# A change to a kernel

A Trainium2 kernel in raw Bass for eight cores. Each change is traced through the code before it is run; then its result is given, and at the end why.

## The inputs

From the reference program:

~~~python
D_MODEL = 1024
BATCH = 4
SEQ = 4096
DEPTH = 1
GLA_HEADS = 4
GLA_DK = D_MODEL // 2
GLA_DV = D_MODEL
GLA_HEAD_K = GLA_DK // GLA_HEADS
GLA_HEAD_V = GLA_DV // GLA_HEADS
GATE_RANK = 16
GATE_TAU = 16.0
CHUNK = 64
CONV_WIDTH = D_MODEL
CONV_K = 3
D_FF = 4 * D_MODEL
EPS = 1e-6
N_MOD = 6
SPLITS = [GLA_DK, GLA_DK, GLA_DV, GLA_DV, GATE_RANK,
          CONV_WIDTH, CONV_WIDTH, CONV_WIDTH, D_MODEL, D_MODEL]
IN_WIDTH = sum(SPLITS)
SPLIT_IDX = [int(s) for s in np.cumsum(SPLITS)[:-1]]
kernel_name = "hybrid_gla_shortconv_adaln_block"
def setup_inputs(seed: int = 0) -> dict:
    key = jax.random.key(seed)
    ks = jax.random.split(key, 20)
    L, D = DEPTH, D_MODEL
    nrm = lambda k, shape, s: jax.random.normal(k, shape, jnp.float32) * s
    return {
        "x": jax.random.normal(ks[0], (BATCH, SEQ, D), jnp.float32),
        "c": jax.random.normal(ks[1], (BATCH, D), jnp.float32),
        "w_ada": nrm(ks[2], (L, D, N_MOD * D), 0.2 * D ** -0.5),
        "b_ada": nrm(ks[3], (L, N_MOD * D), 0.02),
        "norm1_w": 1.0 + nrm(ks[4], (L, D), 0.02),
        "w_in": nrm(ks[5], (L, D, IN_WIDTH), D ** -0.5),
        "w_gate_up": nrm(ks[6], (L, GATE_RANK, GLA_DK), GATE_RANK ** -0.5),
        "b_gate": nrm(ks[7], (L, GLA_DK), 0.02),
        "gla_norm_w": 1.0 + nrm(ks[8], (L, GLA_HEAD_V), 0.02),
        "conv_w": nrm(ks[9], (L, CONV_K, CONV_WIDTH), CONV_K ** -0.5),
        "w_proj_a": nrm(ks[10], (L, GLA_DV, D), GLA_DV ** -0.5),
        "w_proj_b": nrm(ks[11], (L, CONV_WIDTH, D), CONV_WIDTH ** -0.5),
        "w_out": nrm(ks[12], (L, D, D), D ** -0.5),
        "norm2_w": 1.0 + nrm(ks[13], (L, D), 0.02),
        "w_mlp1": nrm(ks[14], (L, D, D_FF), D ** -0.5),
        "w_mlp2": nrm(ks[15], (L, D_FF, D), D_FF ** -0.5),
        "final_norm_w": 1.0 + nrm(ks[16], (D,), 0.02),
    }
~~~

## The kernel

This version passes the check below. Parts that the changes do not touch are left out, as marked.

~~~python
import numpy as np
from contextlib import ExitStack
import concourse.bass as bass
import concourse.mybir as mybir
from concourse.bass_utils import run_bass_kernel_spmd
F32 = mybir.dt.float32
BF16 = mybir.dt.bfloat16
AF = mybir.ActivationFunctionType
ALU = mybir.AluOpType
D = 1024
SUBS = (17, 15)
NTMP = 6
# ... lines 13 to 24 left out
class Prog:
# ... lines 26 to 35 left out
    def op(self, eng, fn, reads=(), writes=(), dma=None, cost=0.2):
        if isinstance(eng, str):
            eng, fn, cost = (eng,), (fn,), (cost,)
        self.ops.append((eng, fn, list(reads), list(writes), dma, cost))
    def schedule(self, sizes):
# ... lines 41 to 44 left out
        users, first = {}, [[] for _ in range(n)]
        touch = [[] for _ in range(n)]
        for i, (eng, fn, reads, writes, dma, cost) in enumerate(self.ops):
            for k in reads:
                if k in last_w:
                    preds[i].add(last_w[k])
                readers.setdefault(k, []).append(i)
# ... lines 52 to 57 left out
            for k in dict.fromkeys(reads + writes):
                if k[0] in sizes:
                    if k not in users:
                        users[k] = 0
                        first[i].append(k)
                    users[k] += 1
                    touch[i].append(k)
            if dma is not None:
# ... lines 66 to 69 left out
        for i in range(n):
            for p in preds[i]:
                succ[p].append(i)
# ... lines 73 to 80 left out
        def fit(i, oldest):
            t, got = 0.0, []
            for k in first[i]:
# ... lines 84 to 86 left out
                av = [b for b in range(0, len(fr) - w + 1, w) if all(fr[b + d] is not None for d in range(w))
# ... lines 88 to 92 left out
                got.append((kind, b, w))
            return t, got
        while len(order) < n:
            best = None
            for e in self.ENGS:
                cand = None
                for j, i in enumerate(todo[e][:WINDOW[e]]):
# ... lines 100 to 102 left out
                    if first[i]:
                        t, got = fit(i, j == 0)
                        if got is None:
# ... lines 106 to 113 left out
                    if cand is None or key < cand[0]:
                        cand = (key, st, i, e, got)
                if cand is not None and (best is None or cand[1] < best[1]):
                    best = cand
            if best is None:
# ... lines 119 to 126 left out
            idle = 0.0 if dma is not None else st - free[e]
            order.append((i, engs.index(e), idle))
            cost = cost[engs.index(e)]
            if dma is not None:
# ... lines 131 to 151 left out
            for j in succ[i]:
                left[j] -= 1
                if dma is not None and self.ops[j][4] == dma and not (set(self.ops[j][2] + self.ops[j][3]) & set(writes)):
# ... lines 155 to 169 left out
    def emit(self, eng, fn, reads, writes, dma):
        deps = []
        is_dma = dma is not None
        for k in reads:
            ev = self.last_w.get(k)
            if ev is not None:
                deps.append(ev)
        for k in writes:
            ev = self.last_w.get(k)
            if ev is not None and (is_dma or ev.dma or ev.eng != eng or eng != "pe"):
                deps.append(ev)
            for ev in self.readers.get(k, ()):
                if is_dma or ev.dma or ev.eng != eng or eng != "pe":
                    deps.append(ev)
# ... lines 184 to 192 left out
        if fn is None:
            self.streams[eng].append((list(waits.items()), None, None, 0))
# ... lines 195 to 208 left out
        for k in reads:
            self.readers.setdefault(k, []).append(ev)
# ... lines 211 to 213 left out
        self.streams[eng].append((list(waits.items()), fn, sem, amt))
# ... lines 215 to 224 left out
    def k(self, *spans):
        out = []
        for a, n in (spans or ((0, self.n),)):
            lo, hi = self.off + a * self.es, self.off + (a + n) * self.es
            out += [("S", i) for i in range(lo // BLK, (hi + BLK - 1) // BLK)]
        return out
# ... lines 231 to 233 left out
def tiles(widths, prev):
    out, s0 = [], 0
    for i, n in enumerate(widths):
        out.append(Tile(i, s0, n, prev))
        s0 += n
    return out
# ... lines 240 to 257 left out
def build_nc():
    nc = bass.Bass("TRN2", target_bir_lowering=False)
    def din(name, shape):
        return nc.dram_tensor(name, shape, F32, kind="ExternalInput").ap()
    x_cur = din("x_cur", [SUBS[0], 128, D])
    x_prev = din("x_prev", [SUBS[0], 128, D])
    W = {
        "ada": din("w_ada", [12, 128, 4096]), "k": din("w_k", [1, 128, 4096]),
        "q": din("w_q", [1, 128, 4096]), "v": din("w_v", [2, 128, 4096]),
        "g": din("w_g", [2, 128, 4096]), "c": din("w_conv", [8, 128, 3072]),
        "m": din("w_merge", [8, 128, 4096]), "o": din("w_o", [2, 128, 4096]),
        "w1": din("w1", [8, 128, 4096]), "w2": din("w2", [8, 128, 4096]),
    }
    wlr_d = din("w_lr", [128, 128])
    consts_d = din("consts", [128, NCONST])
    fnwb_d = din("fnw_b", [128, D])
    bgb_d = din("bgate_b", [128, 2 * D])
    wga_d = din("w_gate", [16, 512])
    half_d = nc.dram_tensor("half", [1, 1], mybir.dt.int32, kind="ExternalInput").ap()
    out_d = nc.dram_tensor("out", [SUBS[0] * 128, D], F32, kind="ExternalOutput").ap()
    with ExitStack() as es:
        def sb(name, shape, dt):
            return es.enter_context(nc.sbuf_tensor(name, shape, dt))
        wlr = sb("wlr", [128, 8, 128], BF16)
        wg6 = sb("wg6", [128, 512], BF16)
        cmask = sb("cmask", [128, 128], BF16)
        smask = sb("smask", [128, 512], BF16)
        hTh = sb("hTh", [128, 8, 2], BF16)
        cst = sb("cst", [128, NCONST], F32)
        ident = sb("ident", [128, 128], BF16)
        ce = sb("ce", [128, 8], F32)
        cact = sb("cact", [128, 8], F32)
        cact_bf = sb("cact_bf", [128, 8], BF16)
        sh_bf = sb("sh_bf", [128, 8], BF16)
        modT = sb("modT", [128, 32], F32)
        a1T = sb("a1T", [128, 8], F32)
        a2T = sb("a2T", [128, 8], F32)
        ss = sb("ss", [128, 4], F32)
        lnv = sb("lnv", [128, 4], F32)
        rstd = sb("rstd", [128, 4], F32)
        sso = sb("sso", [128, 16], F32)
        lno = sb("lno", [128, 16], F32)
        rso = sb("rso", [128, 16], F32)
        shb = ce
        xh = lno[:, 0:8].bitcast(BF16).rearrange("p (k j) -> p k j", j=2)
        ks = sb("ks", [128, 4], F32)
        ksp = sb("ksp", [128, 20], F32)
        dec = [sb(f"dec{i}", [128, 16], F32) for i in range(2)]
        done1 = sb("done1", [128, 4], F32)
        nbg = sb("nbg", [128, 4], F32)
        base = (nc.sbuf_base + 63) // 64 * 64
        KB = 1024
        psf = [es.enter_context(nc.psum_tensor(f"psf{i}", [128, 512], F32)) for i in range(8)]
        psb = [p_[:, :].bitcast(BF16) for p_ in psf]
        views = {}
        def record(P, place, first):
            main = tiles((4, 4, 3, 3, 3) if first else (4, 4, 4, 3), False)
            past = [] if first else tiles((4, 4, 3, 3, 3), True)
            seq = past + main
            NS = SUBS[0 if first else 1]
            NT = len(main)
            NW = 4 if first else 5
            oA = NW * 8 * KB
            oB = oA + (34 if first else 32) * KB
            oD = oB + (68 if first else 64) * KB
            oE = oD + (34 if first else 32) * KB
            oF = oE + 8 * KB
            oT = oF + 14 * KB
            def B(name, shape, dt, off):
                if (name, first) not in views:
                    views[name, first] = Buf(nc, base, name + ("_a" if first else "_b"), shape, dt, off)
                return views[name, first]
            wsl = [B(f"wsl{i}", [4096], BF16, i * 8 * KB) for i in range(NW)]
            hT = [B(f"hT{t.i}", [8, t.w], BF16, oA + t.s0 * 2 * KB) for t in main]
            hTp = [B(f"hTp{t.i}", [8, t.w], BF16, oA + (16 + (t.i + 1) % 2 * 8) * KB) for t in past]
            Mb = B("Mb", [4, 1024], BF16, oA + 16 * KB)
            MT = B("MT", [8, 512], BF16, oA + 24 * KB)
            h32T = B("h32T", [8, 128], F32, oA + 8 * KB)
            hTs = B("hTs", [8, 512], BF16, oA + 16 * KB)
            xT = B("xT", [8, 512], BF16, oD + 16 * KB)
            x32T = B("x32T", [8, 128], F32, oA + 24 * KB)
            junk = B("junk", [1024], BF16, oA + 12 * KB)
            ogT = [B(f"ogT{t.i}", [8, t.w], BF16, oB + t.s0 * 4 * KB) for t in main]
            cbuT = [B(f"cbuT{t.i}", [8, t.w], BF16, oB + (t.s0 * 4 + t.n * 2) * KB) for t in main]
            x1 = [B(f"x1_{i}", [1024], F32, oB + i * 4 * KB) for i in range(NS)]
            if first:
                w32q = B("w32q", [8, 512], F32, oB)
                w32k = B("w32k", [8, 512], F32, oB + 16 * KB)
                xb = B("xb", [4, 1024], F32, oB + 48 * KB)
                xnb = [B(f"xnb{i}", [4, 1024], BF16, oB + (32 + 8 * i) * KB) for i in range(2)]
                xns = {("m", i): xnb[j] for i, j in enumerate((0, 1, 0, 1, 1))}
                v0_off, vsel = oB + 24 * KB, 1
            else:
                xb = B("xb", [4, 1024], F32, oB + 32 * KB)
                xnb = [B(f"xnb{i}", [4, 1024], BF16, oB + o * KB) for i, o in enumerate((0, 8, 48, 56))]
                xns = {("p", i): xnb[i % 4] for i in range(5)}
                xns.update({("m", i): xnb[1 if i == 0 else 3] for i in range(4)})
                v0_off, vsel = oB + 48 * KB, 0
            qdT = [B(f"qdT{i}", [4, 512], BF16, oD + 12 * KB * i) for i in range(2)]
            kdT = [B(f"kdT{i}", [4, 512], BF16, oD + 12 * KB * i + 4 * KB) for i in range(2)]
            ke = [B(f"ke{i}", [4, 512], BF16, oD + 12 * KB * i + 8 * KB) for i in range(2)]
            v_sb = [B("v0", [4, 1024], BF16, v0_off), B("v1", [4, 1024], BF16, oD + 24 * KB)]
            xn32 = B("xn32", [1024], F32, oD)
            Bx = B("Bx", [4, 514], F32, oD + 12 * KB)
            Mf = B("Mf", [4, 512], F32, oD + 20 * KB + 256)
            qd32 = B("qd32", [4, 128], F32, oD + 12 * KB)
            kd32 = B("kd32", [4, 128], F32, oD + 14 * KB)
            oU = oD + (12 if NT % 2 else 0) * KB
            ub = [B(f"ub{i}", [514], F32, oU + i * 2304) for i in range(3)]
            cbm = B("cbm", [8, 128], BF16, oU + 8 * KB)
            zT = [B(f"zT{t.i}", [8, t.w], BF16, oD + t.s0 * 2 * KB) for t in main]
            aT = [B(f"aT{i}", [8, 512], BF16, oD + i * 8 * KB) for i in range(3)]
            Bt = B("Bt", [4, 512], F32, oE)
            gb = [B("g1b", [1024], F32, oE), B("g2b", [1024], F32, oE + 4 * KB)]
            S32 = B("S32", [4, 256], F32, oF)
            S_bf = [B(f"S_bf{i}", [4, 256], BF16, oF + 4 * KB + i * 2 * KB) for i in range(2)]
            scb = [B(f"scb{i}", [512], BF16, oF + 8 * KB + i * KB) for i in range(2)]
            on = [B(f"on{i}", [4, 256], BF16, oF + 10 * KB + i * 2 * KB) for i in range(2)]
            identf = B("identf", [128], F32, oF + 13 * KB)
            wlrs = B("wlrs", [8, 16], BF16, oF + 12 * KB)
            ksr = B("ksr", [512], F32, oF + 6 * KB)
            shv = B("shv", [2, 512], F32, oF + 8 * KB)
            xn2 = B("xn2", [7, 1024], BF16, oF)
            fnw = B("fnw", [1024], F32, oF)
            tmps = [B(f"tmp{i}", [512], F32, oT + i * 2 * KB) for i in range(NTMP)]
            tmp_pairs = [B(f"tmpp{i}", [2, 512], F32, oT + i * 4 * KB) for i in range(NTMP // 2)]
            def size(ap):
                return int(np.prod(ap.shape[1:]))
            def A(out, in_, func, r, w, **kw):
                P.op("act", lambda e: e.activation(out=out, in_=in_, func=func, **kw), r, w,
                     cost=0.19 + 0.00083 * size(in_) + (0.2 if "accum_out" in kw else 0.0))
            def V(fn, out, r, w, fixed=0.13, each=0.00109):
                P.op("dve", fn, r, w, cost=fixed + each * size(out))
            def Vtt(out, a, b, op, r, w):
                V(lambda e: e.tensor_tensor(out=out, in0=a, in1=b, op=op), out, r, w)
# ... lines 393 to 404 left out
            def AV(out, in_, r, w, scale=None, bias=None):
                kw = {} if scale is None else {"scale": scale}
                if bias is not None:
                    kw["bias"] = bias
                func = AF.Copy if bias is None else AF.Identity
                def av(e):
                    if scale is None:
                        return e.tensor_copy(out=out, in_=in_)
                    if bias is None:
                        return e.tensor_scalar_mul(out=out, in0=in_, scalar1=scale)
                    return e.tensor_scalar(out=out, in0=in_, scalar1=scale, scalar2=bias, op0=ALU.mult, op1=ALU.add)
                P.op(("act", "dve"), (lambda e: e.activation(out=out, in_=in_, func=func, **kw), av), r, w,
                     cost=(0.19 + 0.00083 * size(in_), 0.13 + 0.0008 * size(in_)))
# ... lines 418 to 429 left out
            def TR(trs, r, w, idn=None):
                idn = ident if idn is None else idn
# ... lines 432 to 437 left out
            T0 = seq[0]
            SH = [("modT", 0), ("modT", 4)]
            made = [0]
            def where(kind, *more):
                made[0] += 1
                k = (kind, made[0]) + more
                return (0, [k]) if place is None else (place[k], None)
# ... lines 445 to 463 left out
            def cast(name):
                j, w32 = (4, w32k) if name == "k" else (5, w32q)
                keys = [("w", j % NW)] + [("cast", name, kc) for kc in range(8)]
                for kc in range(8):
                    o, i_ = wsl[j % NW].t[:, kc * 512:(kc + 1) * 512], w32.t[:, kc, :]
                    rd, wr = w32.k((kc * 512, 512)) + [("free", j % NW)], [keys[1 + kc]]
                    if name == "q" or kc % 3:
                        V(lambda e, o=o, i_=i_: e.tensor_copy(out=o, in_=i_), o, rd, wr, each=0.00045)
                    else:
                        A(o, i_, AF.Copy, rd, wr)
# ... lines 474 to 480 left out
            def done_w(n=1, after=()):
                for _ in range(n):
                    j = wd[0] + NW
                    wd[0] += 1
                    if j < len(plan_):
                        rec_load(j, after)
            def hbuf(T):
                return hTp[T.i] if T.prev else hT[T.i]
# ... lines 489 to 550 left out
            def mod_finish(which):
                sc0, nw0, dst, key = (8, C_N1, a1T, "a1T") if which == 1 else (24, C_N2, a2T, "a2T")
# ... lines 553 to 571 left out
            def xscale(T, s):
                xn = xn_of(T)
                xk = xb.k((s * 1024, 1024))
                AV(xn.t[:, s, :], xb.t[:, s, :], xk + [("rstd", s)], xn.k((s * 1024, 1024)), scale=rstd[:, s:s + 1])
                if first and T is main[0] and s == 0:
# ... lines 577 to 583 left out
            def tr_piece(T, kc):
                xn, h_ = xn_of(T), hbuf(T)
                def f():
                    _, pk, pb = bank()
                    TR([(pb[:, s * 128:(s + 1) * 128], xn.t[:, s, kc * 128:(kc + 1) * 128]) for s in range(T.n)],
                       xnk(T) + (SH if T is T0 else []), pk)
                    hk = h_.k((kc * T.w, T.w))
                    if T.prev:
                        AV(h_.t[:, kc, :], pb[:, 0:T.w], pk + ["a1T"], hk, scale=a1T[:, kc:kc + 1])
                    else:
                        AV(h_.t[:, kc, :], pb[:, 0:T.w], pk + ["a1T"] + SH, hk, scale=a1T[:, kc:kc + 1], bias=modT[:, kc:kc + 1])
# ... lines 595 to 599 left out
            def lr_piece(T, got=None):
                h_, w = hbuf(T), T.w
                def f():
# ... lines 603 to 606 left out
                    if got or T.prev:
                        AV(R, p_[:, 0:w], pk + ["ce"], lk, scale=1.0, bias=shb[:, 4:5])
                        Vstt(r_[64:128, 0:w], p_[64:128, 0:w], shb[64:128, 4:5], R[64:128, :], ALU.add, ALU.subtract,
                             pk + lk + ["ce"], rk)
                    else:
                        AV(R, p_[:, 0:w], pk, lk)
# ... lines 613 to 619 left out
            def gate_pieces(T):
                w = T.w
                single = T is seq[0]
# ... lines 623 to 659 left out
            def weights(T):
                w = T.w
                if T is seq[0]:
# ... lines 663 to 687 left out
            def ktr(par, h, T):
                def f():
                    _, pk, pb = bank()
                    TR([(pb[:, s * 128:(s + 1) * 128], kdT[par].t[:, h, s * 128:(s + 1) * 128]) for s in range(T.n)],
                       kdT[par].k((h * 512, T.w)), pk)
                    AV(ke[par].t[:, h, 0:T.w], pb[:, 0:T.w], pk, ke[par].k((h * 512, T.w)))
                return (0.25, f)
            mbank = {}
            def m_piece(T, h, n):
                xn, end = xn_of(T), T is past[-1]
                def f():
# ... lines 699 to 709 left out
                    if n == 0:
                        if end:
                            AV(Mb.t[:, h, 0:512], p_[:, :], pk, bk)
                    elif T.i == 0:
                        AV(Mf.t[:, h, :], p_[:, :], pk, mk)
                    elif not end:
                        Vtt(Mf.t[:, h, :], Mf.t[:, h, :], p_[:, :], ALU.add, mk + pk, mk)
                    else:
                        Vtt(Mb.t[:, h, 512:1024], Mf.t[:, h, :], p_[:, :], ALU.add, mk + pk, bk)
                return (0.86, f)
            def special_front():
                for half in range(2):
                    p_, pk, _ = bank()
                    TR([(p_[:, j * 128:(j + 1) * 128], xn32.t[:, (half * 4 + j) * 128:(half * 4 + j + 1) * 128]) for j in range(4)],
                       xn32.k() + identf.k(), pk, idn=identf.t)
                    o, wr = x32T.t[:, half * 4:half * 4 + 4, :].rearrange("p k c -> p (k c)"), x32T.k((half * 512, 512))
                    if half:
                        Vcopy(o, p_[:, :], pk, wr)
                    else:
                        A(o, p_[:, :], AF.Copy, pk, wr)
            def special_shift():
                for kc in range(8):
                    o, i_, rd = h32T.t[:, kc, :], x32T.t[:, kc, :], x32T.k((kc * 128, 128)) + ["a1T"] + SH
                    wr = h32T.k((kc * 128, 128))
                    if kc % 2:
                        A(o, i_, AF.Identity, rd, wr, scale=a1T[:, kc:kc + 1], bias=modT[:, kc:kc + 1])
                    else:
                        Vts(o, i_, a1T[:, kc:kc + 1], modT[:, kc:kc + 1], ALU.mult, ALU.add, rd, wr)
            def run(ps):
                for _, f in ps:
                    f()
            for s in range(T0.n):
                sq(T0, s)
                xscale(T0, s)
            for g in range(8):
                Vcopy(wlr[:, :, g * 16:(g + 1) * 16], wlrs.t[:, :, :], wlrs.k(), ["wlr"])
            part = [wgp[1][0][:, :].bitcast(BF16)[0:16, j * 512:(j + 1) * 512] for j in range(2)] + [
                wgp[2][0][:, :].bitcast(BF16)[0:16, 0:512]]
            pk_ = [wgp[1][1], wgp[1][1], wgp[2][1]]
            wf, wr = wgp[0][0][0:16, :], wgp[3][0][0:16, :]
            Vcopy(part[0], wf, wgp[0][1], pk_[0])
            Vtt(wr, wf, part[0], ALU.subtract, wgp[0][1] + pk_[0], wgp[3][1])
            Vcopy(part[1], wr, wgp[3][1], pk_[1])
            Vtt(part[2], wr, part[1], ALU.subtract, wgp[3][1] + pk_[1], pk_[2])
            for n, (row, j) in enumerate(((0, 0), (16, 1), (32, 2), (64, 0), (80, 1), (96, 0))):
                P.op("sp", lambda e, row=row, j=j: e.dma_start(out=wg6[row:row + 16, :], in_=part[j]), pk_[j] + ["wg6"],
                     [("wg6", row)], dma=f"g{n}")
            hold = []
            for kp in range(4):
                _, pk, pb = bank()
                TR([(pb[:, j * 512 + s * 128:j * 512 + (s + 1) * 128], xn_of(T0).t[:, s, (kp * 2 + j) * 128:(kp * 2 + j + 1) * 128])
                    for j in range(2) for s in range(T0.n)], xnk(T0), pk)
                hold.append((pb, pk))
            if first:
                special_front()
                for kp, (pb, pk) in enumerate(hold):
                    for j in range(2):
                        o, i_, wr = xT.t[:, kp * 2 + j, :], pb[:, j * 512:(j + 1) * 512], xT.k(((kp * 2 + j) * 512, 512))
                        if kp % 2:
                            Vcopy(o, i_, pk, wr)
                        else:
                            A(o, i_, AF.Copy, pk, wr)
            ada(2)
            ada(3)
            P.fill_from = len(P.ops)
            mod_finish(1)
            hs = hTs if first else hTp[0]
            for kc in range(8):
                pb, pk = hold[kc // 2]
                o = pb[:, kc % 2 * 512:kc % 2 * 512 + T0.w]
                wr = hs.k((kc * T0.w, T0.w))
                if first:
                    o, pk = xT.t[:, kc, :], xT.k((kc * 512, 512))
                if kc // 2 % 2:
                    Vsmul(hs.t[:, kc, :], o, a1T[:, kc:kc + 1], pk + ["a1T"], wr)
                else:
                    A(hs.t[:, kc, :], o, AF.Copy, pk + ["a1T"], wr, scale=a1T[:, kc:kc + 1])
            if not first:
                for kp, (pb, pk) in enumerate(hold):
                    o, i_ = xh[:, 2 * kp:2 * kp + 2, :], pb[:, :].rearrange("p (j c) -> p j c", j=2)[:, :, 0:2]
                    if kp % 2:
                        Vcopy(o, i_, pk, [("lno", 0), ("lno", 1)])
                    else:
                        A(o, i_, AF.Copy, pk, [("lno", 0), ("lno", 1)])
            lr0 = lr_mm(hs, T0.w)
            wk_, wkk = use("k", 0)
            wkk = [wkk]
            if first:
                wkk = cast("k")
            k0 = [k_mm(hs, h, 128 if first else 0, T0.w) for h in range(4)]
            ada(0)
            ada(1)
            if first:
                done_w(4)
                xload(seq[1], eng="pool")
            else:
                xload(seq[1], after=[("w", 3)])
            Vcopy(sh_bf[:, :], modT[:, 0:8], SH, ["shbf"])
            p_, pk, _ = bank()
            MM([(p_[:, 4:5], wlr[:, kc, :], sh_bf[:, kc:kc + 1], kc == 0, kc == 7) for kc in range(8)]
               + [(p_[:, h:h + 1], wk_[:, kc, h * 128:(h + 1) * 128], sh_bf[:, kc:kc + 1], kc == 0, kc == 7)
                  for h in range(4) for kc in range(8)], ["wlr", "shbf"] + wkk, pk)
            Vcopy(shb[:, 0:5], p_[:, 0:5], pk, ["ce"])
            if first:
                special_shift()
            run([lr_piece(T0, lr0)])
            run(gate_pieces(T0))
            if first:
                for kc in range(8):
                    AV(hT[0].t[:, kc, :], xT.t[:, kc, :], xT.k((kc * 512, 512)) + ["a1T"] + SH, hT[0].k((kc * 512, 512)),
                       scale=a1T[:, kc:kc + 1], bias=modT[:, kc:kc + 1])
            else:
                for j in range(2):
                    t_, tk = tmp()
                    Vtt(t_[:, 0:8].unsqueeze(2), xh[:, :, 1 - j:2 - j], a1T[:, :].unsqueeze(2), ALU.mult, [("lno", 0), ("lno", 1), "a1T"], tk)
                    Vtt(hTh[:, :, j:j + 1], t_[:, 0:8].unsqueeze(2), modT[:, 0:8].unsqueeze(2), ALU.add, tk + SH, ["hTh"])
                weights(T0)
                run(sum([[a, b] for a, b in zip(sq_pieces(seq[1]), xs_pieces(seq[1]))], []))
                xload(seq[2])
            for T in past:
                i = T.i
                nx, nn = seq[i + 1], seq[i + 2]
                if i < 2:
                    done_w(1, xb.k())
                elif i == 2:
                    done_w(2, xb.k())
                tr = [tr_piece(nx, kc) for kc in range(8)]
                kt = [ktr(0, h, T) for h in range(4)]
                ms = [m_piece(T, h, n) for h in range(4) for n in range(2)]
                gs = gate_pieces(nx)
                ks_ = [kprev(T, h, k0[h] if T is T0 else None) for h in range(4)]
                norm = sq_pieces(nn) + (xs_pieces(nn) if nn.i == 0 or nn.prev else [])
                if i:
                    run(tr + [lr_piece(nx)] + norm + gs[0:2] + ks_[0:2] + gs[2:4] + ks_[2:4])
                else:
                    run(ks_)
                run(kt)
                if i == 0:
                    run(ms[0:2] + tr + [lr_piece(nx)] + norm + gs)
                    ms = ms[2:]
                if nx.prev:
                    weights(nx)
                run(ms)
                if i + 3 < len(past) + 2:
                    xload(seq[i + 3])
            wq, wqk = use("q", 0)
            wqk = cast("q") if first else [wqk]
            wv = [use("v", n) for n in range(2)]
            def q_piece(T, h):
                par, w, h_ = T.i % 2, T.w, hT[T.i]
                fine = first and T.i == 0
                w0 = 128 if fine else 0
                def f():
                    E1, E1k = tmp()
                    A(E1[:, 0:w], Bt.t[:, h, 0:w], AF.Exp, Bt.k((h * 512, w)), E1k, scale=-1.0 / 16.0)
                    p_, pk, _ = bank()
                    hs = slice(h * 128, (h + 1) * 128)
                    MM([(p_[:, w0:w], wq[:, kc, hs], h_.t[:, kc, w0:w], kc == 0, kc == 7) for kc in range(8)], wqk + h_.k(), pk)
                    if fine:
                        MM([(p_[:, 0:128], w32q.t[:, kc, hs], h32T.t[:, kc, :], kc == 0, kc == 7) for kc in range(8)],
                           w32q.k() + h32T.k(), pk)
                    Vstt(qdT[par].t[:, h, 0:w], p_[:, 0:w], 128.0 ** -0.5, E1[:, 0:w], ALU.mult, ALU.mult, pk + E1k,
                         qdT[par].k((h * 512, w)))
                    if fine:
                        Vstt(qd32.t[:, h, :], p_[:, 0:128], 128.0 ** -0.5, E1[:, 0:128], ALU.mult, ALU.mult, pk + E1k,
                             qd32.k((h * 128, 128)))
                return (1.73, f)
            def k_piece(T, h):
                par, w, h_ = T.i % 2, T.w, hT[T.i]
                fine = first and T.i == 0
                def f():
                    e2, e2k = tmp()
                    A(e2[:, 0:w], Bt.t[:, h, 0:w], AF.Exp, Bt.k((h * 512, w)), e2k, scale=1.0 / 16.0)
                    kd = kdT[par]
                    if not fine:
                        p_, pk = k_mm(h_, h, 0, w)
                        Vtt(kd.t[:, h, 0:w], p_[:, 0:w], e2[:, 0:w], ALU.mult, pk + e2k, kd.k((h * 512, w)))
                        return
                    p_, pk = k0[h]
                    hs = slice(h * 128, (h + 1) * 128)
                    MM([(p_[:, 0:128], w32k.t[:, kc, hs], h32T.t[:, kc, :], kc == 0, kc == 7) for kc in range(8)],
                       w32k.k() + h32T.k() + pk, pk)
                    Vtt(kd32.t[:, h, :], p_[:, 0:128], e2[:, 0:128], ALU.mult, pk + e2k, kd32.k((h * 128, 128)))
                    Vtt(kd.t[:, h, 0:128], p_[:, 0:128], e2[:, 0:128], ALU.mult, pk + e2k, kd.k((h * 512, 128)))
                    Vstt(kd.t[:, h, 128:w], p_[:, 128:w], shb[:, h:h + 1], e2[:, 128:w], ALU.add, ALU.mult,
                         pk + e2k + ["ce"], kd.k((h * 512 + 128, w - 128)))
                return (1.73, f)
            def v_of(T):
                return v_sb[(T.i + vsel) % 2]
            def v_piece(T, n, s):
                vb, h_ = v_of(T), hT[T.i]
                def f():
# ... lines 902 to 907 left out
                    AV(o, p_[:, :], pk, vk)
                return (1.73, f)
            def s0_pieces():
# ... lines 911 to 922 left out
                def tr(kc):
                    def f():
                        _, pk, pb = bank()
                        TR([(pb[:, h * 128:(h + 1) * 128], Mb.t[:, h, kc * 128:(kc + 1) * 128]) for h in range(4)], Mb.k(), pk)
                        rd = pk + ["a1T"]
                        AV(MT.t[:, kc, :], pb[:, 0:512], rd, MT.k((kc * 512, 512)), scale=a1T[:, kc:kc + 1])
                    return (0.25, f)
                def st(hp):
                    def f():
                        p_, pk, _ = bank()
                        mms = []
                        for j in range(2):
# ... lines 935 to 938 left out
                            mms.append((o, ksr.t[0:1, h * 128:(h + 1) * 128],
# ... lines 940 to 947 left out
            def gla_pieces(T):
# ... lines 949 to 966 left out
                def phaseU(s):
                    cs = slice(s * 128, (s + 1) * 128)
                    g = T.s0 + s
                    def f():
                        pts = []
                        for hp in range(2):
# ... lines 973 to 976 left out
                            pts.append((pt, ptk))
                        for h in range(4):
# ... lines 979 to 981 left out
                            else:
                                U = T if s else main[T.i - 1]
# ... lines 984 to 993 left out
                def phaseO(s):
                    cs = slice(s * 128, (s + 1) * 128)
                    g = T.s0 + s
                    def f():
                        sc, Sb, o_ = scb[g % 2], S_bf[g % 2], on[g % 2]
                        pos = []
                        for hp in range(2):
                            po, pok, _ = bank()
                            mms = []
                            for j in range(2):
                                h = hp * 2 + j
                                mms.append((po[:, j * 256:(j + 1) * 256], sc.t[:, h * 128:(h + 1) * 128],
                                            v_.t[:, s, h * 256:(h + 1) * 256], True, False))
                                mms.append((po[:, j * 256:(j + 1) * 256], qdT[par].t[:, h, cs], Sb.t[:, h, :], False, True))
# ... lines 1008 to 1010 left out
                            pos.append((po, pok))
# ... lines 1012 to 1015 left out
                              o_.k((h * 256, 256)) + [("sso", i0 + h)], accum_out=sso[:, i0 + h:i0 + h + 1])
                        A(lno[:, i0:i0 + 4], sso[:, i0:i0 + 4], AF.Ln, [("sso", i0 + h) for h in range(4)], [("lno", s)],
                          scale=1.0 / 256, bias=EPS)
                        A(rso[:, i0:i0 + 4], lno[:, i0:i0 + 4], AF.Exp, [("lno", s)], [("rso", s)], scale=-0.5)
                        st[s] = pos
                    return (1.0, f)
                def phaseN(s):
                    g = T.s0 + s
                    i0 = s * 4
                    def f():
                        o_ = on[g % 2]
                        for h in range(4):
                            po, pok = st[s][h // 2]
                            src = po[:, (h % 2) * 256:(h % 2 + 1) * 256]
                            rd, wr = pok + [("rso", s)], o_.k((h * 256, 256))
                            if h < 2:
                                A(o_.t[:, h, :], src, AF.Copy, rd, wr, scale=rso[:, i0 + h:i0 + h + 1])
                            else:
                                Vsmul(o_.t[:, h, :], src, rso[:, i0 + h:i0 + h + 1], rd, wr)
                    return (2.0, f)
                def phaseT(s):
                    g = T.s0 + s
                    def f():
                        o_ = on[g % 2]
                        _, pk, pb = bank()
                        TR([(pb[:, kc * 128:(kc + 1) * 128], o_.t[:, kc // 2, (kc % 2) * 128:(kc % 2) * 128 + 128]) for kc in range(8)],
                           o_.k(), pk)
                        og = ogT[T.i]
                        AV(og.t[:, :, s * 128:(s + 1) * 128], pb[:, :].rearrange("p (k c) -> p k c", k=8), pk,
                           [x for kc in range(8) for x in og.k((kc * T.w + s * 128, 128))])
                    return (1.0, f)
                out = [phaseA(0)] + ([phaseU(0)] if T.s0 < NS - 1 else [])
                for s in range(T.n):
                    out.append(phaseO(s))
                    if s < T.n - 1:
                        out += [phaseA(s + 1)] + ([phaseU(s + 1)] if T.s0 + s + 1 < NS - 1 else [])
                    out += [phaseN(s), phaseT(s)]
                return out
            def dense(T):
                vs = [v_piece(T, n, s) for n in range(2) for s in range(T.n)]
                nx = main[T.i + 1] if T.i + 1 < NT else None
                nn = main[T.i + 2] if T.i + 2 < NT else None
                out = []
                if T.i == 0:
                    if first:
                        for h in range(4):
                            out += [k_piece(T, h)]
                        for h in range(4):
                            out += [ktr(0, h, T), q_piece(T, h)]
                        out += sq_pieces(nx)
                    out += xs_pieces(nx)
                if nn:
                    out.append((0.01, lambda: xload(nn)))
                tr = [tr_piece(nx, kc) for kc in range(8)] if nx else []
                if not (first and T.i == 0):
                    for h in range(4):
                        out += [q_piece(T, h), k_piece(T, h), vs.pop(0), ktr(T.i % 2, h, T)]
                        out += tr[2 * h:2 * h + 2] if T.i else []
                out.append((0.01, lambda: done_w(2 if nx is None else 0)))
                if nx is None:
                    return out + vs
                gs = gate_pieces(nx)
                norm = sq_pieces(nn) if nn else []
                rest = (tr if T.i == 0 else []) + [lr_piece(nx)] + gs[0:2] + norm[0:2] + gs[2:4] + norm[2:]
                k_ = max(1, (len(rest) + len(vs) - 1) // len(vs))
                while vs or rest:
                    out += rest[0:k_] + vs[0:1]
                    rest, vs = rest[k_:], vs[1:]
                return out + (xs_pieces(nn) if nn else [])
            if first:
                P.op("pool", lambda e: e.memset(S32.t[:, :, :], 0.0), [], S32.k())
                P.op("pool", lambda e: e.memset(S_bf[0].t[:, :, :], 0.0), [], S_bf[0].k())
                run(dense(main[0]))
            else:
                for j in range(len(past) - 1):
                    Vtt(ks[:, :], ksp[:, 0:4] if j == 0 else ks[:, :], ksp[:, j * 4 + 4:j * 4 + 8], ALU.add,
                        [("ksp", 0), ("ksp", j + 1), "ks"], ["ks"])
                d0 = dense(main[0])
                run(d0[0:12])
                weave(d0[12:], s0_pieces())
            for T in main[1:]:
                weave(gla_pieces(main[T.i - 1]), dense(T))
            done_w(2)
            def cw_ap(m, j):
                c = C_CW + m * 3 + j
                return cst[:, c:c + 1]
            ubi = [0]
            cw = {}
            def conv_piece(m, T):
                w, h_ = T.w, hT[T.i]
                def f():
                    if T.i == 0:
                        cw[m] = use("c", m)
                    wc, wck = cw[m]
                    if T.i == 0 and first:
                        u0 = ub[ubi[0] % 3]
                        P.op("pool", lambda e: e.memset(u0.t[:, 0:2], 0.0), [], u0.k())
                    elif T.i == 0:
                        ph, phk, _ = bank()
                        MM([(ph[:, 0:2], wc[:, kc, :], hTh[:, kc, :], kc == 0, kc == 7) for kc in range(8)]
                           + [(ph[:, 2:4], wc[:, 8 + kc, :], hTh[:, kc, :], kc == 0, kc == 7) for kc in range(8)],
                           [wck, "hTh"], phk)
                        th, thk = tmp()
                        A(th[:, 0:2], ph[:, 0:2], AF.Copy, phk, thk)
                        u0 = ub[ubi[0] % 3]
                        Vtt(u0.t[:, 0:2], th[:, 0:2], ph[:, 2:4], ALU.mult, thk + phk, u0.k())
                    ps = []
                    for j in range(3):
                        p_, pk, _ = bank()
                        MM([(p_[:, 0:w], wc[:, 8 * j + kc, :], h_.t[:, kc, :], kc == 0, kc == 7) for kc in range(8)], [wck] + h_.k(), pk)
                        ps.append((p_, pk))
                    (pc, pck), (px, pxk), (pb_, pbk) = ps
                    c_, ck = tmp()
                    AV(c_[:, 0:w], pc[:, 0:w], pck, ck)
                    u = ub[ubi[0] % 3]
                    ubi[0] += 1
# ... lines 1132 to 1137 left out
                    AV(a_, u.t[:, 2:w + 2], u.k() + ["cst"], ak, scale=cw_ap(m, 2))
# ... lines 1139 to 1141 left out
                    if T.i == NT - 1:
                        done_w()
                return (5.2 * w / 512, f)
            def ada_piece(ci):
                def f():
# ... lines 1147 to 1153 left out
                    done_w()
# ... lines 1155 to 1158 left out
            for m in range(8):
                cps += [conv_piece(m, T) for T in main] + [ada_piece(4 + m)]
            weave(gla_pieces(main[-1]), cps[0:2 * NT])
            run(cps[2 * NT:])
            wgs = [use("g", n) for n in range(2)]
            for m in range(8):
                wg_, wgk = wgs[m // 4]
                for T in main:
                    w, h_, og = T.w, hT[T.i], ogT[T.i]
# ... lines 1168 to 1175 left out
                if m % 4 == 3:
                    done_w()
            for m in range(8):
                wm, wmk = use("m", m)
                for T in main:
                    w, z = T.w, zT[T.i]
                    outs = []
                    for j, src in ((0, ogT[T.i]), (1, hT[T.i]), (2, cbuT[T.i]), (3, hT[T.i])):
# ... lines 1184 to 1186 left out
                        if j % 2:
# ... lines 1188 to 1190 left out
                            outs.append((r_, rk))
# ... lines 1192 to 1195 left out
                done_w()
            def x1v(s, n=None):
                return x1[s].t[:, :] if n is None else x1[s].t[:, n * 512:(n + 1) * 512]
            def x1k(s, n=None):
                return x1[s].k() if n is None else x1[s].k((n * 512, 512))
# ... lines 1201 to 1213 left out
            def flush():
                while late:
                    late.pop(0)()
            def o_sub(T, c):
# ... lines 1218 to 1227 left out
                late.append(lambda: Vsmul(xn2.t[:, s % 7, :], x1v(s), rstd[:, j:j + 1], x1k(s) + [("rstd", j)], xk))
            def tr2(T):
                h_, w = hT[T.i], T.w
                if T.i == NT - 1:
                    flush()
                for kc in range(8):
                    _, pk, pb = bank()
                    rows = [(T.s0 + c) % 7 for c in range(T.n)]
                    TR([(pb[:, c * 128:(c + 1) * 128], xn2.t[:, r, kc * 128:(kc + 1) * 128]) for c, r in enumerate(rows)],
                       [k for r in rows for k in xn2.k((r * 1024, 1024))], pk)
                    rd = pk + ["a2T", ("modT", 16), ("modT", 20)]
                    AV(h_.t[:, kc, :], pb[:, 0:w], rd, h_.k((kc * w, w)), scale=a2T[:, kc:kc + 1], bias=modT[:, 16 + kc:17 + kc])
# ... lines 1240 to 1242 left out
            def w1_stage(qd, t):
                T = main[t]
                w, h_ = T.w, hT[t]
# ... lines 1246 to 1251 left out
                def piece(mb):
                    def f():
# ... lines 1254 to 1268 left out
                        if t == NT - 1 and mb == 7:
                            done_w(2)
                    return (1.73 * w / 512, f)
                return [piece(mb) for mb in range(8)]
            def store(s, n=None, eng="sp"):
                r = slice(s * 128, (s + 1) * 128)
                if n is None:
# ... lines 1276 to 1279 left out
            def final_norm(s):
# ... lines 1281 to 1293 left out
                late.append(whole)
            def last_subtile(a_):
                s, c, j = NS - 1, main[-1].n - 1, (NS - 1) % 4
# ... lines 1297 to 1323 left out
            def w2_stage(qd, t):
                a_ = ats[qd, t]
                T = main[t]
                def piece(c):
                    def f():
# ... lines 1329 to 1341 left out
                        if t == NT - 1 and c == T.n - 1:
                            done_w(2)
# ... lines 1344 to 1348 left out
            o_stage(main[0])
            o_sub(main[1], 0)
            o_sub(main[1], 1)
            tr2(main[0])
            for c in range(2, main[1].n):
                o_sub(main[1], c)
            run(w1_stage(0, 0))
            for t in range(1, NT):
                tr2(main[t])
                if t + 1 < NT:
                    o_stage(main[t + 1])
                if t + 2 == NT:
                    done_w(2)
# ... lines 1362 to 1366 left out
            run(w2_stage(*todo2.pop(0)))
            while len(todo1) > 1:
                run(w1_stage(*todo1.pop(0)))
                while len(todo2) > len(todo1) + 1:
                    run(w2_stage(*todo2.pop(0)))
            before = w2_stage(*todo2.pop(0))
            weave(w1_stage(*todo1.pop(0)), before[:-1])
            run(before[-1:])
            run(w2_stage(*todo2.pop(0)))
# ... lines 1376 to 1385 left out
        for first in (True, False):
# ... lines 1387 to 1392 left out
            progs.append(P)
# ... lines 1394 to 1396 left out
        def run_stream(eng_name):
            def body(e):
                def go(P):
                    for (waits, fn, sem, amt) in P.streams[eng_name]:
                        for (s_, v_) in waits:
                            e.wait_ge(S[s_], v_)
                        if fn is not None:
# ... lines 1404 to 1417 left out
def kernel(x, c, w_ada, b_ada, norm1_w, w_in, w_gate_up, b_gate, gla_norm_w, conv_w,
# ... lines 1419 to 1425 left out
    pa, pb = f(w_proj_a)[0], f(w_proj_b)[0]
# ... lines 1427 to 1431 left out
    shared = {
# ... lines 1433 to 1436 left out
        "w_merge": np.ascontiguousarray(np.stack([np.concatenate(
            [cols(w, o + m * 128, 128).reshape(128, 1024) for w, o in ((pa, 0), (w_in, GA0), (pb, 0), (w_in, GB0))], axis=1)
# ... lines 1439 to 1457 left out
    if _NC is None:
# ... lines 1459 to 1461 left out
    for i in range(8):
# ... lines 1463 to 1473 left out
        in_maps.append(m)
# ... lines 1475 to 1484 left out
~~~

## The check

Each version is built for the chip and then run in the instruction-level simulator with its race detector on. The run must end, and the outputs must be finite and agree with the reference within bounds. A version can fail by a data race, a semaphore race, a deadlock, NaN or inf, wrong values, a read of memory that it has not written, or a refusal by the build. The simulator fills memory that was never written with NaN and refuses most reads of bytes that still belong to an earlier tile.

## Change 1, to the kernel above

~~~diff
--- before.py
+++ after.py
@@ -311,7 +311,7 @@
         psb = [p_[:, :].bitcast(BF16) for p_ in psf]
         views = {}
         def record(P, place, first):
-            main = tiles((4, 4, 3, 3, 3) if first else (4, 4, 4, 3), False)
+            main = tiles((3, 3, 4, 4, 3) if first else (4, 4, 4, 3), False)
             past = [] if first else tiles((4, 4, 3, 3, 3), True)
             seq = past + main
             NS = SUBS[0 if first else 1]
@@ -333,8 +333,8 @@
             Mb = B("Mb", [4, 1024], BF16, oA + 16 * KB)
             MT = B("MT", [8, 512], BF16, oA + 24 * KB)
             h32T = B("h32T", [8, 128], F32, oA + 8 * KB)
-            hTs = B("hTs", [8, 512], BF16, oA + 16 * KB)
-            xT = B("xT", [8, 512], BF16, oD + 16 * KB)
+            hTs = B("hTs", [8, main[0].w], BF16, oA + 16 * KB)
+            xT = B("xT", [8, main[0].w], BF16, oD + 16 * KB)
             x32T = B("x32T", [8, 128], F32, oA + 24 * KB)
             junk = B("junk", [1024], BF16, oA + 12 * KB)
             ogT = [B(f"ogT{t.i}", [8, t.w], BF16, oB + t.s0 * 4 * KB) for t in main]
@@ -764,7 +764,7 @@
                 special_front()
                 for kp, (pb, pk) in enumerate(hold):
                     for j in range(2):
-                        o, i_, wr = xT.t[:, kp * 2 + j, :], pb[:, j * 512:(j + 1) * 512], xT.k(((kp * 2 + j) * 512, 512))
+                        o, i_, wr = xT.t[:, kp * 2 + j, :], pb[:, j * 512:j * 512 + T0.w], xT.k(((kp * 2 + j) * T0.w, T0.w))
                         if kp % 2:
                             Vcopy(o, i_, pk, wr)
                         else:
@@ -779,7 +779,7 @@
                 o = pb[:, kc % 2 * 512:kc % 2 * 512 + T0.w]
                 wr = hs.k((kc * T0.w, T0.w))
                 if first:
-                    o, pk = xT.t[:, kc, :], xT.k((kc * 512, 512))
+                    o, pk = xT.t[:, kc, :], xT.k((kc * T0.w, T0.w))
                 if kc // 2 % 2:
                     Vsmul(hs.t[:, kc, :], o, a1T[:, kc:kc + 1], pk + ["a1T"], wr)
                 else:
@@ -816,7 +816,7 @@
             run(gate_pieces(T0))
             if first:
                 for kc in range(8):
-                    AV(hT[0].t[:, kc, :], xT.t[:, kc, :], xT.k((kc * 512, 512)) + ["a1T"] + SH, hT[0].k((kc * 512, 512)),
+                    AV(hT[0].t[:, kc, :], xT.t[:, kc, :], xT.k((kc * T0.w, T0.w)) + ["a1T"] + SH, hT[0].k((kc * T0.w, T0.w)),
                        scale=a1T[:, kc:kc + 1], bias=modT[:, kc:kc + 1])
             else:
                 for j in range(2):
~~~

### Trace

1. Hunks, in order.
   - `main` for `first` becomes (3,3,4,4,3). This moves `hT`, `ogT`, `cbuT` and `zT` of tiles 1 to 3 of that program, and `cbuT0`.
   - `hTs` and `xT` shrink from 8×512 to 8×384 bf16, which is 6 KB each.
   - The `xT` evacuation now takes `T0.w` columns with matching keys.
   - The `hs` producer uses `T0.w` keys on `xT`.
   - The `hT[0]` producer uses `T0.w` keys on both sides.

2. Totals. 3+3+4+4+3 = 17 = `SUBS[0]`, and NT stays 5, so the `oU` parity and the `xns` map keep their form. The starts s0 become 0, 3, 6, 10, 14, where they were 0, 4, 8, 11, 14. The region sizes oA to oT do not depend on the split, so there is no new space demand.

3. First tile, w = 384. `hold` transposes `for s in range(T0.n)`, writing columns j*512 to j*512+383. Would the evacuation read column 384 and beyond, never written? The new source `pb[:, j * 512:j * 512 + T0.w]` stops at 384. The output is `xT.t[:, kc, :]`, 384 wide, and the key (kc*384, 384) matches its row pitch. `hs` and `hT[0]` are also 384 wide. Closed.

4. Fine path. `k_mm(hs, h, 128, 384)` supplies columns 128..383, and `k_piece` reads `p_[:, 128:w]` plus 0..127 from the fp32 matmul. Both ranges are written. `q_piece` does the same with w0 = 128. Closed.

5. The oA region.
   - `hT0` is 0..6 KB, `hT1` 6..12, `hT2` 12..20, `hT3` 20..28, `hT4` 28..34.
   - `h32T` is 8..12 KB, under `hT1`. In `dense(main[0])` the k and q pieces that read it come before `rest`, which holds the `tr` that writes `hT1`. Closed.
   - `hTs` (16..22) and `x32T` (24..28) lie under `hT2` and `hT3`, whose first writes come in later dense stages. Their printed reads are in the front part.
   - `junk` (12..14) moves from under `hT1` to under `hT2`. The lines that use it are left out, so nothing is concluded.

6. The oD region. `xT` is now 16..22 KB, inside its former 16..24, so it meets no new neighbour. `zT` comes after the GLA stage.

7. The oB region, with `ogT` at s0*4 KB and a length of n*2 KB.
   - `ogT0` 0..6, `ogT1` 12..18, `ogT2` 24..32, `ogT3` 40..48, `ogT4` 56..62.
   - Fixed residents: `w32q` 0..16, `w32k` 16..32, `xnb0` 32..40, `xnb1` 40..48, `xb` 48..64, and `v0` at `v0_off` = oB+24 KB, so 24..32 KB.
   - `ogT2` now covers exactly `v0`. With the old split `ogT2` was 32..38 and `ogT1` 16..24, both clear of it.

8. Is `v0` live when `ogT2` is written? `v_of(T)` returns `v_sb[(T.i + vsel) % 2]` with vsel = 1, so tile 1 and tile 3 use `v0`, and tiles 0, 2 and 4 use `v1`. The loop is `weave(gla_pieces(main[T.i - 1]), dense(T))`.
   - T = 1: gla(0) writes `ogT0` 0..6, and dense(1) writes `v0`. Disjoint.
   - T = 2: gla(1) reads `v0` and writes `ogT1` 12..18. Disjoint.
   - T = 3: gla(2) `phaseT` writes `ogT2` 24..32, while dense(3) writes tile 3's v into `v0` 24..32. Same bytes.
   - T = 4: gla(3) `phaseO` reads `v_.t[:, s, h * 256:...]`, tile 3's v. `ogT2` is needed later, in the merge loop `(0, ogT[T.i])`.

9. Can any order save both values? Both must be held from the T = 3 stage on: `v0` until gla(3) has run, and `ogT2` until the merge. Each piece fills all 8 KB over the stage (4×1024 bf16 against 8×512 bf16). Whichever write is recorded last on a byte wins. If v comes last, the merge reads v as gated attention input. If `ogT2` comes last, gla(3) reads normalized outputs as v, and the state carries that into tile 4. The collision is certain for every weave.

10. Race or wrong value? `Buf.k` returns `("S", i)` keys by absolute offset, so `ogT2` and `v0` share keys. `emit` adds the last writer and the readers for each write, so the accesses are ordered. No unordered pair follows. Every byte has been written with ordinary bf16 activations, so neither NaN nor unwritten memory follows either.

11. Other oB moves. `ogT3` 40..48 lies on `xnb1`. Tile 4 uses `xnb1`, but its `tr` sits in dense(3), before gla(3) writes in the next stage. `ogT4` lies on `xb`, after the last load has been used. `cbuT2` 32..40 is written in the conv stage. `x1` stays within each tile's own span. `xn2` with `% 7` holds rows 0..4 (tile 0's three and two of tile 1) before the first `tr2`. All of these close.

12. Weighing. The first-tile width changes are consistent. The one fault is the alias of `ogT2` with `v0` in the `first` program. It is certain, ordered and finite, and it spoils outputs from subtile 6 or 10 onward on the cores running that program. The forecast is wrong values.

Verdict before the run: it gives wrong values (chance of passing: 4 in 100).

### Result

The version read memory that it had not written, or went out of bounds.

~~~text
RuntimeError: Attempt to read data for sbuf tensor v0_a_97 (id: 86) accessed memory that's potentially conflicting with
  - ogT2_a_61 (line 221, 
~~~

## Trying a fix

Steps 7 to 9 found this fault: the message's `v0_a` and `ogT2_a` are `v0` and `ogT2` of the `first` program, both at `oB` + 24..32 KB. The message is cut after line 221. The repair must give `v0` 8 KB clear of every live `ogT`.

~~~diff
--- before.py
+++ after.py
@@ -345,7 +345,7 @@
                 w32k = B("w32k", [8, 512], F32, oB + 16 * KB)
                 xb = B("xb", [4, 1024], F32, oB + 48 * KB)
-                xnb = [B(f"xnb{i}", [4, 1024], BF16, oB + (32 + 8 * i) * KB) for i in range(2)]
-                xns = {("m", i): xnb[j] for i, j in enumerate((0, 1, 0, 1, 1))}
-                v0_off, vsel = oB + 24 * KB, 1
+                xnb = [B(f"xnb{i}", [4, 1024], BF16, oB + o * KB) for i, o in enumerate((32, 40, 24))]
+                xns = {("m", i): xnb[j] for i, j in enumerate((0, 1, 2, 1, 1))}
+                v0_off, vsel = oB + 32 * KB, 1
             else:
                 xb = B("xb", [4, 1024], F32, oB + 32 * KB)
~~~

`v0` moves to 32..40 KB, under `cbuT2`, whose writes follow gla(3). Tile 0's `xnb[0]` there is dead before `dense(main[1])`. Tile 2 normalizes into 24..32 KB after the `w32k` reads, and its transposes finish in `dense(main[1])`, before `ogT2`. No space is added. The risk is a left-out line that uses `xnb` directly or expects a first tile of 512 columns, which the first fault could have hidden. A pass is likely. Chance of passing: 79 in 100.

The patched version passed the check.

The run confirms that no read of the patched program is refused and that it gives values within bounds; it was not run on a chip. The patch cures the fault and keeps the (3, 3, 4, 4, 3) split in full. In exchange, tile 2's normalized rows now wait for the reads of `w32k` on 24..32 KB. The risk about left-out lines was a guess and did not show. No other printed place needs mending.

## Why change 1 failed

The deciding rule is the stated check: the simulator refuses most reads of bytes that still belong to an earlier tile. The message names `v0` but not the reading instruction. It is likely a matmul of gla(3) on tile 3's v: the one in `phaseO` is printed, and left-out lines of `phaseU` may hold another.

Before the change, tile 2 started at subtile 8, so `ogT2` was 32..38 KB and `ogT1` 16..24 KB, both clear of `v0`. A chip would be harmed too: two live values share the same 8 KB and one destroys the other, as the code alone shows (not run).

The trace in hindsight. Steps 7 to 9 hold. Step 10 went wrong: "neither NaN nor unwritten memory follows either". It tested only whether the bytes had ever been written, and assumed that ordered, finite data would reach the comparison. The check also "refuses most reads of bytes that still belong to an earlier tile", and `B(...)` makes `v0` and `ogT2` separate named buffers over one range.

Step 9 already held what was needed. Whichever of the two values is written last on a byte, a read of the other one is refused, in gla(3) or in the later loops that use `ogT`. Either refusal comes before the outputs are compared, so step 12 should have named a read of another tile's data. Its spoiled outputs describe a machine without that check.

The shared `("S", i)` keys order the accesses but do not preserve the contents. The passing run of the patched version shows no second fault behind this one.

To carry over. When a tile split changes offsets computed from `s0`, list each moved buffer against fixed-offset buffers with their live stages. If two live named buffers overlap, expect this simulator to refuse most such reads before any value comparison, even where the writes are ordered and finite.
